# A change to a kernel

A Trainium2 kernel in Tile. Each change is traced through the code before it is run; then its result is given, and at the end why.

## The inputs

From the reference program:

~~~python
D_MODEL = 1024
BATCH = 1
SEQ = 512
DEPTH = 2
DA_HEADS = 4
DA_QK_DIM = 64
DA_V_DIM = 2 * DA_QK_DIM
DA_ROT_DIM = DA_QK_DIM // 4
ROPE_THETA = 500000.0
Q_BLOCK = 128
RET_HEADS = 4
RET_QK_DIM = 32
RET_V_DIM = 2 * RET_QK_DIM
RET_THETA = 10000.0
RET_CHUNK = 128
POOL_GROUPS = 4
POOL_DIM = 64
POOL_WINDOWS = (2, 4, 8, 16)
DA_WIDTH = DA_HEADS * DA_V_DIM
RET_WIDTH = RET_HEADS * RET_V_DIM
POOL_WIDTH = POOL_GROUPS * POOL_DIM
MIX_WIDTH = DA_WIDTH + RET_WIDTH + POOL_WIDTH
SPLIT_SIZES = (DA_HEADS * 2 * DA_QK_DIM, DA_HEADS * 2 * DA_QK_DIM, DA_WIDTH,
               RET_HEADS * RET_QK_DIM, RET_HEADS * RET_QK_DIM, RET_WIDTH, RET_WIDTH,
               POOL_WIDTH)
IN_WIDTH = 2560
D_FF = 2816
CONV_WIDTH = 3
EPS = 1e-6
HEAD_DIM = 64
N_HEADS_TOTAL = D_MODEL // HEAD_DIM
N_SB_HEADS = N_HEADS_TOTAL // 4
DIL_GROUPS = ((128, 1), (512, 4), (2048, 16))
N_DIL_GROUPS = len(DIL_GROUPS)
HEADS_PER_GROUP = (N_HEADS_TOTAL - N_SB_HEADS) // N_DIL_GROUPS
def setup_inputs(seed=0):
    out = dict(first_inputs(seed))
    for name, value in second_inputs(seed + 1).items():
        if name != "x":
            out[name + "_2"] = value
    return out
def setup_inputs(seed=0):
    import zlib
    import numpy as np
    out = dict(_drawn_inputs(seed))
    spreads = {}
    factors = {'norm_ffn1_2': 4.159, 'norm_mix_2': 3.731, 'norm_ffn2_2': 4.237}
    for name, (base, spread) in spreads.items():
        noise = np.random.default_rng([zlib.crc32(name.encode()), seed]).standard_normal(out[name].shape)
        drawn = base * np.exp(spread * noise) if base else spread * noise
        out[name] = __import__('jax').numpy.asarray(drawn.astype(out[name].dtype))
    for name, factor in factors.items():
        out[name] = (out[name] * factor).astype(out[name].dtype)
    return out
~~~

## The kernel

This version passes the check below. Parts that the changes do not touch are left out, as marked.

~~~python
import math
from contextlib import ExitStack
import ml_dtypes
import numpy as np
import concourse.bass as bass
import concourse.tile as tile
from concourse import mybir
from concourse._compat import with_exitstack
F32 = mybir.dt.float32
F32R = mybir.dt.float32r
BF = mybir.dt.bfloat16
AF = mybir.ActivationFunctionType
OP = mybir.AluOpType
AX = mybir.AxisListType.X
L = 2
D = 1024
T = 512
NT = T // 128
KD = D // 128
FF = 2816
KF = FF // 128
EPS = 1e-6
NEG = -1e30
CHUNK = 1024
MM3 = 640
STAGES = [(kind, l) for l in range(L) for kind in ("mix1", "mlp1")]
STAGES += [(kind, l) for l in range(L) for kind in ("ffn1", "mix2", "ffn2")]
MIX_ORDER = (4, 5, 0, 1, 2, 6, 7, 3)
N_CHUNKS = {"mix1": 20 + 8, "mlp1": 2 * KF + KF, "ffn1": 3 * KF, "ffn2": 3 * KF, "mix2": 40 + 4 + 8}
class Stream:
    def __init__(self, nc, raw_pool, split_pool, n_raw, n_split):
        self.nc, self.raw_pool, self.split_pool = nc, raw_pool, split_pool
        self.n_raw, self.n_split = n_raw, n_split
        self.specs, self.raw, self.parts = [], {}, {}
        self.loaded = self.split = self.taken = 0
        self.done = set()
        self.oldest = 0
    def load_ahead(self):
        while self.loaded < len(self.specs) and self.loaded - self.split < self.n_raw:
            t = self.raw_pool.tile([128, CHUNK], F32, name="wraw")
            self.nc.sync.dma_start(t, self.specs[self.loaded])
            self.raw[self.loaded] = t
            self.loaded += 1
    def split_ahead(self):
        while self.split < len(self.specs) and self.split - self.oldest < self.n_split:
            self.load_ahead()
            t = self.raw.pop(self.split)
            hi = self.split_pool.tile([128, CHUNK], F32R, name="whi")
            lo = self.split_pool.tile([128, CHUNK], F32R, name="wlo")
            self.nc.scalar.activation(hi, t, AF.Copy)
            self.nc.vector.tensor_sub(lo, t, hi.bitcast(F32))
            self.parts[self.split] = (hi, lo)
            self.split += 1
            self.load_ahead()
    def take(self):
        i = self.taken
        self.taken += 1
        self.split_ahead()
        return i, self.parts[i]
    def release(self, i):
        self.done.add(i)
        del self.parts[i]
        while self.oldest in self.done:
            self.done.remove(self.oldest)
            self.oldest += 1
        self.split_ahead()
class Background:
    def __init__(self):
        self.work, self.credit = [], 0.0
class Block:
    def __init__(self, tc, ctx, a, out):
        self.tc, self.nc, self.a, self.out = tc, tc.nc, a, out
        pool = lambda name, bufs=1, **kw: ctx.enter_context(tc.tile_pool(name=name, bufs=bufs, **kw))
# ... lines 74 to 87 left out
    def tick(self, ns):
        self.clock += ns
        while self.pending and self.pending[0][0] <= self.clock:
            self.pending.pop(0)[2]()
        self.run_soon()
        for b in (self.bg, self.side):
            b.credit += ns
            while b.work and b.credit > 0:
                b.credit -= self.step(b)
            if not b.work:
                b.credit = min(b.credit, 0.0)
    @staticmethod
    def step(b):
        try:
            return next(b.work[0])
        except StopIteration:
            b.work.pop(0)
            return 0.0
    def after(self, ns, f):
        self.soon.append((self.clock + ns, f))
    def run_soon(self, always=False):
        while self.soon and (always or self.soon[0][0] <= self.clock):
            self.soon.pop(0)[1]()
    def until(self, ready):
        self.forced = True
        while not ready():
            self.run_soon(True)
            for b in (self.bg, self.side):
                if b.work:
                    self.step(b)
        self.forced = False
    def drain(self):
        self.until(lambda: not self.bg.work and not self.side.work)
    def bank(self, tag, name):
        return self.psum.tile([128, 512], F32, name=name, tag=tag)
    def flip(self):
        self.dense_tag = "b" if self.dense_tag == "a" else "a"
    def split_to(self, hi, lo, src):
        self.nc.scalar.activation(hi, src, AF.Copy)
        self.nc.vector.tensor_sub(lo, src, hi.bitcast(F32))
    def rstd(self, out, ss, n):
        w = ss.shape[-1]
        self.nc.gpsimd.tensor_scalar(out, ss, 1.0 / n, EPS, op0=OP.mult, op1=OP.add)
        self.nc.gpsimd.tensor_tensor(out, out, self.mhalf[:, :w], op=OP.pow)
    def load_gain(self, src):
        g = self.gains.tile([128, D], F32, name="gain")
        self.nc.sync.dma_start(g, bass.AP(tensor=src.tensor, offset=src.offset, ap=[[0, 128], [1, D]]))
        return g
    def mm3a(self, ps, w, h, first, last):
        mm = self.nc.tensor.matmul
        mm(ps, w[0], h[0], start=first, stop=False)
        mm(ps, w[0], h[1], start=False, stop=False)
        mm(ps, w[1], h[0], start=False, stop=last)
    def mm3b(self, ps, h, w, first, last):
        mm = self.nc.tensor.matmul
        mm(ps, h[0], w[0], start=first, stop=False)
        mm(ps, h[0], w[1], start=False, stop=False)
        mm(ps, h[1], w[0], start=False, stop=last)
    def square_sum(self, acc, src, scale=1.0):
        s = self.sq.tile([128, 512], BF, name="sqs")
        self.nc.scalar.activation(s, src, AF.Square, scale=scale, accum_out=acc)
    def x_ready(self, t, n, ss):
        self.square_sum(ss[:, n:n + 1], self.X[:, t, n * 512:(n + 1) * 512])
    def new_h(self):
        self.H = (self.keep.tile([128, KD, T], F32R, name="h_hi"), self.keep.tile([128, KD, T], F32R, name="h_lo"))
    def x_rstd(self, ss):
        r = self.small.tile([128, 2], F32, name="rs")
        self.nc.gpsimd.tensor_add(r[:, 0:1], ss[:, 0:1], ss[:, 1:2])
        self.rstd(r[:, 1:2], r[:, 0:1], D)
        return r[:, 1:2]
    def scaled_rows(self, t, r, gain):
        parts = []
        for n in range(2):
            xn = self.small.tile([128, 512], F32, name="xn", bufs=4)
            self.nc.vector.scalar_tensor_tensor(xn, self.X[:, t, n * 512:(n + 1) * 512], r,
                                                gain[:, n * 512:(n + 1) * 512], op0=OP.mult, op1=OP.mult)
            parts.append(xn)
        return parts
    def to_h(self, t, parts, tag):
        nc = self.nc
        for n in range(2):
            p = self.psum.tile([128, 4, 128], F32, name="ph", tag=tag)
            for j in range(4):
                nc.tensor.transpose(p[:, j, :], parts[n][:, j * 128:(j + 1) * 128], self.ident)
            hi = self.H[0][:, 4 * n:4 * n + 4, t * 128:(t + 1) * 128]
            lo = self.H[1][:, 4 * n:4 * n + 4, t * 128:(t + 1) * 128]
            self.split_to(hi, lo, p)
    def later(self, ns, t, f):
        self.pending.append((self.clock + ns, t, f))
        self.pending.sort(key=lambda x: x[0])
    def flush(self, t):
        while True:
            i = next((i for i, x in enumerate(self.pending) if x[1] <= t), None)
            if i is None:
                return
            self.pending.pop(i)[2]()
    def fm(self, evacs, halves=False):
        tag = self.dense_tag
        blocks = []
        n = self.n_half if halves else 0
        if halves and n < len(evacs):
            self.fm(evacs[:n], True)
            return self.fm(evacs[n:])
        groups = [evacs] if halves else [[e] for e in evacs]
        for group in groups:
            got = []
            for e in group:
                if not halves:
                    got.append((self.st.take(), self.bank(tag, "pa"), e))
            if halves:
                for h in range(2):
                    self.flush(2 * h + 1)
                    for j, e in enumerate(group):
                        if h == 0:
                            got.append((self.st.take(), self.bank(tag, "pa"), e))
                        (i, w), ps, _ = got[j]
                        c = slice(h * 256, (h + 1) * 256)
                        self.fm_block(ps, w, c, 256)
                        if h == 1:
                            self.st.release(i)
                            got[j][2](ps)
            else:
                for (i, w), ps, e in got:
                    self.fm_block(ps, w, slice(0, 512), 512)
                    e(ps)
                    self.st.release(i)
    def fm_block(self, ps, w, c, n):
        for k in range(KD):
            wk = [x[:, k * 128:(k + 1) * 128] for x in w]
            self.mm3a(ps[:, c], wk, [x[:, k, c] for x in self.H], k == 0, k == KD - 1)
            self.tick(MM3 * n / 512)
    def tm(self, nk, width, rows, evac, tag, tail=0, opens=False):
        per = CHUNK // width
        n_chunks = nk // per
        head = max(0, n_chunks - tail)
        ps = [self.psum.tile([128, width], F32, name="pb", tag=tag) for _ in range(NT)]
        def one(w, k, t):
            j = k % per
            wk = [x[:, j * width:(j + 1) * width] for x in w]
            self.mm3b(ps[t], rows(k, t), wk, k == 0, k == nk - 1)
            self.tick(MM3 * width / 512)
        for c in range(head):
            i, w = self.st.take()
            for k in range(c * per, (c + 1) * per):
                for t in range(NT):
                    one(w, k, t)
            self.st.release(i)
        if head == n_chunks:
            for t in range(NT):
                evac(t, ps[t])
            return
        got = []
        for t in range(NT):
            if opens:
                self.flush(max(self.opened, t))
            for c in range(n_chunks - head):
                if t == 0:
                    got.append(self.st.take())
                i, w = got[c]
                for k in range((head + c) * per, (head + c + 1) * per):
                    one(w, k, t)
                if t == NT - 1:
                    self.st.release(i)
            evac(t, ps[t])
    def finish(self, nk, rows, gain, scale=None, post=None, final=False):
# ... lines 253 to 256 left out
        ss = [self.small.tile([128, 2], F32, name=f"ss{t}", tag="ss", bufs=8) for t in range(NT)]
        if post is not None:
            y0 = [None] * NT
            ys = [self.small.tile([128, 4], F32, name=f"ys{t}", tag="ss", bufs=8) for t in range(NT)]
        def part0(t, ps):
            if post is None:
                x = self.X[:, t, :512]
                nc.vector.scalar_tensor_tensor(x, ps, scale, x, op0=OP.mult, op1=OP.add)
                self.x_ready(t, 0, ss[t])
            else:
                y0[t] = ps
                self.square_sum(ys[t][:, 0:1], ps)
                nc.vector.tensor_mul(ps, ps, post[:, :512])
        def part1(t, ps):
# ... lines 271 to 278 left out
            def add():
                nc.vector.tensor_mul(ps, ps, post[:, 512:])
                for n, src in ((0, y0[t]), (1, ps)):
                    x = self.X[:, t, n * 512:(n + 1) * 512]
                    nc.vector.scalar_tensor_tensor(x, src, ys[t][:, 3:4], x, op0=OP.mult, op1=OP.add)
                def sums():
                    self.x_ready(t, 0, ss[t])
                    normed(t)
                self.later(1900, t, sums)
            self.later(1200, t, add)
        def normed(t):
            self.x_ready(t, 1, ss[t])
            r = self.x_rstd(ss[t])
            def rows_of_h():
                parts = self.scaled_rows(t, r, gain)
                if final:
                    for n in range(2):
                        nc.sync.dma_start(self.out[0, t * 128:(t + 1) * 128, n * 512:(n + 1) * 512], parts[n])
                else:
                    inside = t < (2 if post is not None else NT - 1)
                    self.later(1800 if inside else math.inf, t, lambda: self.to_h(t, parts, first))
            self.later(2300, t, rows_of_h)
# ... lines 301 to 303 left out
        self.tm(nk, 512, rows, part1, last, tail=3 if post is None else 4)
# ... lines 305 to 308 left out
    def begin(self, gain):
# ... lines 310 to 319 left out
        def sums(t):
            ss = self.small.tile([128, 2], F32, name="ss", tag="ss", bufs=8)
            for n in range(2):
                self.x_ready(t, n, ss)
            r[t] = self.x_rstd(ss)
        def scaled(t):
            rows[t] = self.scaled_rows(t, r[t], gain)
        def chain(t):
            sums(t)
            scaled(t)
        def turn(t):
            self.to_h(t, rows.pop(t), "b")
            if t == 1:
                self.st.n_split, self.opened = n_split, 1
# ... lines 334 to 344 left out
    def mlp(self, conv, next_gain, final, post=None):
        nc = self.nc
        hid = (self.phase.tile([128, KF, T], F32R, name="hid_hi"), self.phase.tile([128, KF, T], F32R, name="hid_lo"))
        acts = {}
        def put(f, h):
            nc.scalar.activation(hid[0][:, f], h, AF.Copy)
            nc.vector.tensor_sub(hid[1][:, f], h, hid[0][:, f].bitcast(F32))
        def swiglu(i, ps):
            f, up = divmod(i, 2)
            if not up:
                g = self.phase.tile([128, 512], F32, name="act", bufs=3)
                nc.scalar.activation(g, ps, AF.Silu)
                acts[f] = g
            else:
                g = acts.pop(f)
                nc.vector.tensor_mul(g, g, ps)
                put(f, g)
        def conv_gelu(i, ps):
            f, val = divmod(i, 2)
            cw, cb = conv
            c = self.phase.tile([128, 512], F32, name="cv", tag="act", bufs=3)
# ... lines 366 to 382 left out
    def mlp1(self, l, next_gain, final):
        nc, a = self.nc, self.a
        cw = self.phase.tile([128, 3, 2 * KF], F32, name="cw")
        cb = self.phase.tile([128, 2 * KF + 12], F32, name="cb")[:, :2 * KF]
        nc.sync.dma_start(cw, a["conv_w"][l])
        nc.sync.dma_start(cb, a["conv_b"][l])
        post = a["norm_mlp_post"][l]
        self.mlp((cw, cb), next_gain, final, post)
    def ffn(self, l, next_gain, final):
        self.mlp(None, next_gain, final)
    def scratch(self, name):
        return self.phase.tile([128, 512], F32, name=name, tag="scr", bufs=self.n_scr)
    def spare(self, name):
        return self.small.tile([128, 512], F32, name=name, tag="xn", bufs=4)
    def rope(self, out, ps, mask, cos, sin):
        nc = self.nc
        sh = self.scratch("sh")
        nc.vector.stream_shuffle(sh, ps, mask)
        nc.vector.tensor_mul(out, ps, cos)
        nc.gpsimd.tensor_mul(sh, sh, sin)
        nc.gpsimd.tensor_add(out, out, sh)
    ROPE16 = [i ^ 8 if i < 16 else i for i in range(32)]
    ROPE32 = [i ^ 16 for i in range(32)]
    def fm_parts(self, tag, bufs):
        return [self.phase.tile([128, T], F32R, name=f"{tag}_{s}", tag=tag, bufs=bufs) for s in ("hi", "lo")]
    def other_tag(self):
        self.bg_tag = "b" if self.dense_tag == "a" else "a"
    def load_masks(self, n):
        consts = BF_CONSTS[:n]
        w = sum(n for _, n in consts)
        t = self.phase.tile([128, w], BF, name="masks")
        self.nc.gpsimd.dma_start(t, self.a["c_bf"][:, :w])
        at = 0
        for name, width in consts:
            setattr(self, name, t[:, at:at + width])
            at += width
        return t
    def mix1(self, l, next_gain, final):
        nc, a, ph = self.nc, self.a, self.phase
# ... lines 422 to 425 left out
        rope_da = ph.tile([128, 2, T], F32, name="rope_da")
# ... lines 427 to 431 left out
        v_da = ph.tile([128, NT, 512], F32, name="v_da")
        vg = ph.tile([128, NT, 512], F32, name="vg")
        mix = {None: None}
        self.mix_tiles = [self.fm_parts("mix", 16)]
        small = ph.tile([128, 56], F32, name="small")
        cols, lam, share = small[:, :8], small[:, 8:16], small[:, 16:50].rearrange("p (c n) -> p c n", c=2)
        load(cols, a["mix_cols"][l])
        pw = ph.tile([128, 2, 128], F32, name="pw")
        rope_q, rope_k = [], []
        def late_loads():
            load = nc.gpsimd.dma_start
            self.load_masks(3)
            for src, tabs in (("c_rope_rq", rope_q), ("c_rope_rk", rope_k)):
                for j in range(2):
                    tabs.append(self.spare(src[2:] + str(j)))
                    load(tabs[j], a[src][:, j])
            nc.gpsimd.memset(pw, 0.0)
            for s in range(2):
                p = slice(64 * s, 64 * s + 64)
                load(pw[p, :, p], a["pool_w"][l, p])
            load(share, a["c_share"])
        post = a["norm_mix_post"][l]
        neglam = lam[:, 5:6]
        def lambdas():
            nc.vector.tensor_mul(lams[:, 0], lams[:, 0], lams[:, 1])
            nc.vector.tensor_mul(lams[:, 2], lams[:, 2], lams[:, 3])
            nc.vector.reduce_sum(lam[:, 0:1], lams[:, 0], axis=AX)
            nc.vector.reduce_sum(lam[:, 1:2], lams[:, 2], axis=AX)
            nc.scalar.activation(lam[:, 2:4], lam[:, 0:2], AF.Exp)
            nc.vector.tensor_sub(lam[:, 4:5], lam[:, 3:4], lam[:, 2:3])
            nc.vector.tensor_scalar(lam[:, 5:6], lam[:, 4:5], -lam_init, None, op0=OP.add)
            nc.vector.tensor_scalar(cols[:, 0:1], cols[:, 0:1], 1.0 - lam_init, None, op0=OP.mult)
        fm, u = {}, {}
        new_fm = lambda name, dt=F32: ph.tile([128, T], dt, name="fm" + name, tag="fm", bufs=10)
        def to_fm(name, mask, tab):
            def evac(ps):
                fm[name] = new_fm(name)
                self.rope(fm[name], ps, mask, *tab)
            return evac
        def to_parts(name, free):
            def evac(ps):
                raw = self.scratch("raw")
                self.rope(raw, ps, self.ROPE16, *rope_da)
                def split():
                    self.until(lambda: free in mix)
                    fm[name] = new_fm(name + "h", F32R), new_fm(name + "l", F32R)
                    self.split_to(*fm[name], raw)
                    fm[name, "at"] = self.clock
                self.after(4500, split)
            return evac
        def to_u(c):
            def evac(ps):
                self.until(lambda: ("scored", 1) in mix)
                u[c] = new_fm(f"u{c}")
                nc.scalar.activation(u[c], ps, AF.Copy)
            return evac
        def to_tm(dst):
            def evac(t, ps):
                nc.scalar.activation(dst[:, t], ps, AF.Copy)
            return evac
# ... lines 492 to 495 left out
        def to_vg(t, ps):
            nc.scalar.activation(vg[:, t, :256], ps[:, :256], AF.Copy)
            nc.scalar.activation(vg[:, t, 256:], ps[:, 256:], AF.Silu)
        self.tm(KD, 512, h_rows, to_vg, dense, tail=4, opens=True)
        late_loads()
        lambdas()
        self.tm(KD, 512, h_rows, to_tm(v_da), dense, tail=1)
# ... lines 503 to 511 left out
        def rows(k, t):
            k = MIX_ORDER[k]
            self.until(lambda: k in mix)
            return [x[:, t * 128:(t + 1) * 128] for x in mix[k]]
        self.finish(KD, rows, next_gain, post=post, final=final)
    def new_mix(self):
        return self.mix_tiles.pop() if self.mix_tiles else self.fm_parts("mix", 16)
    def diff_attention(self, fm, v, neglam, gcol, mix):
        nc = self.nc
        units = [(h, t) for h in range(4) for t in range(NT)]
        raw, e, at, rec, o, oms = {}, {}, {}, {}, {}, {}
        def scores(h, t):
            n = 128 * (t + 1)
            q, k = fm[f"q{h}"], fm[f"k{h}"]
            if t == 0:
                rec[h] = self.small.tile([128, NT, 2], F32, name="rec", bufs=4)
            st = self.small.tile([128, 8], F32, name="st")
# ... lines 529 to 547 left out
        def weigh(h, t):
            n = 128 * (t + 1)
            es, st = raw.pop((h, t))
            r = rec[h][:, t]
            nc.vector.reciprocal(r, st[:, 4:6])
            nc.vector.scalar_tensor_tensor(st[:, 6:7], r[:, 1:2], st[:, 4:5], neglam, op0=OP.mult, op1=OP.mult)
            x0, x1 = es[0][1], es[1][1]
            nc.vector.scalar_tensor_tensor(x0[:, :n], x1[:, :n], st[:, 6:7], x0[:, :n], op0=OP.mult, op1=OP.add)
            e[h, t] = x0
        def turn(h, t):
            n = 128 * (t + 1)
            x = e.pop((h, t))
            ps = self.bank(self.bg_tag, "pat")
            for b in range(t + 1):
                nc.tensor.transpose(ps[:, b * 128:(b + 1) * 128], x[:, b * 128:(b + 1) * 128], self.ident)
            y = self.scratch("at")
            nc.scalar.activation(y[:, :n], ps[:, :n], AF.Copy)
            at[h, t] = y
        def values(h, t):
            y = at.pop((h, t))
            if t == 0:
                o[h] = self.psum.tile([128, NT, 128], F32, name="po", tag=self.bg_tag)
                oms[h] = self.small.tile([128, 3, NT], F32, name="oms")
# ... lines 571 to 573 left out
            s = self.sq.tile([128, 512], BF, name="sqs")
# ... lines 575 to 578 left out
        def norm(h):
            m = oms.pop(h)
            nc.vector.tensor_mul(m[:, 2], m[:, 1], rec[h][:, :, 0])
            x = self.scratch("on").rearrange("p (t d) -> p t d", t=NT)
            nc.vector.tensor_mul(x, o.pop(h), m[:, 2, :, None].to_broadcast([128, NT, 128]))
            return x
        def store(h, x):
            ps = self.bank(self.bg_tag, "pot")
            for t in range(NT):
                nc.tensor.transpose(ps[:, t * 128:(t + 1) * 128], x[:, t], self.ident)
            mix[h] = self.new_mix()
            self.split_scaled(mix[h], ps, gcol)
# ... lines 591 to 612 left out
    def split_scaled(self, dst, ps, col):
        nc = self.nc
        nc.scalar.activation(dst[0], ps, AF.Identity, bias=0.0, scale=col)
        nc.vector.scalar_tensor_tensor(dst[1], ps, col, dst[0].bitcast(F32), op0=OP.mult, op1=OP.subtract)
    def retention(self, fm, vg, gcols, mix):
        nc = self.nc
        mm = nc.tensor.matmul
# ... lines 620 to 623 left out
        ps = self.bank(self.bg_tag, "pkt")
# ... lines 625 to 629 left out
        for h in range(4):
            p = slice(32 * h, 32 * h + 32)
            ps = self.psum.tile([128, NT, 128], F32, name="prs", tag=self.bg_tag)
# ... lines 633 to 640 left out
        for t in range(NT - 1):
            pst = self.psum.tile([128, 4, 64], F32, name="pst", tag=self.bg_tag)
            mm(pst, kt[:, t * 128:(t + 1) * 128], vg[:, t, :256], start=True, stop=True)
            x = self.phase.tile([128, 4, 64], F32, name="state", bufs=3)
# ... lines 645 to 653 left out
        xs = []
        for j in range(2):
            o = self.psum.tile([128, 2, 4, 64], F32, name="pr", tag=self.bg_tag)
            for t in (2 * j, 2 * j + 1):
# ... lines 658 to 660 left out
                if t > 0:
                    mm(o[:, t % 2], q[:, t * 128:(t + 1) * 128], state[t - 1], start=False, stop=True,
                       skip_group_check=True)
            ps = o.rearrange("p t h d -> p (t h) d")
            st = self.small.tile([128, 4, 8], F32, name="rst", bufs=2)
            nc.vector.reduce_sum(st[:, 0], ps, axis=AX, negate=True)
            nc.vector.tensor_scalar(st[:, 1], st[:, 0], 1.0 / 64, None, op0=OP.mult)
            x = self.scratch("rc").rearrange("p (g d) -> p g d", g=8)
            nc.vector.tensor_add(x, ps, st[:, 1, :, None].to_broadcast([128, 8, 64]))
            s = self.scratch("rsq").rearrange("p (g d) -> p g d", g=8)
            nc.gpsimd.tensor_mul(s, x, x)
            nc.vector.reduce_sum(st[:, 2], s, axis=AX)
            self.rstd(st[:, 3], st[:, 2], 64)
            nc.gpsimd.tensor_mul(s.rearrange("p (t h) d -> p t (h d)", t=2), x.rearrange("p (t h) d -> p t (h d)", t=2),
                                 sg[:, 2 * j:2 * j + 2])
            y = self.scratch("rn").rearrange("p (g d) -> p g d", g=8)
            nc.gpsimd.tensor_mul(y, s, st[:, 3, :, None].to_broadcast([128, 8, 64]))
            xs.append(y)
            if j == 1:
                mix["ret"] = True
            yield 2500
        yield 5000
        for c in range(2):
            ps = self.bank(self.bg_tag, "prt")
            for t in range(NT):
                src = xs[t // 2][:, 4 * (t % 2) + 2 * c:4 * (t % 2) + 2 * c + 2]
                nc.tensor.transpose(ps[:, t * 128:(t + 1) * 128], src.rearrange("p h d -> p (h d)"), self.ident)
            parts = self.new_mix()
            self.split_scaled(parts, ps, gcols[:, c:c + 1])
            mix[4 + c] = parts
            yield 1000
    def pooling(self, u, share, pw, gcols, mix):
        nc = self.nc
        upper = slice(64, 128)
        pooled = {}
        for c in (1, 0):
            x = u[c]
            for n in (1, 2, 4, 8)[:2 + 2 * c]:
                last = n == 2 * 4 ** c
                p = upper if last else slice(0, 128)
                y = self.scratch("pl")
                if last:
                    nc.scalar.activation(y[:64], x[:64], AF.Copy)
                nc.vector.tensor_copy(y[p, :n], x[p, :n])
                nc.gpsimd.tensor_add(y[p, n:], x[p, n:], x[p, :T - n])
# ... lines 706 to 713 left out
        for c in (1, 0):
            ps = self.bank(self.bg_tag, "ppy")
            nc.tensor.matmul(ps, pw[:, c], pooled[c], start=True, stop=True)
            parts = self.new_mix()
# ... lines 718 to 720 left out
    def mix2(self, l, next_gain, final):
        nc, a, ph = self.nc, self.a, self.phase
        self.n_scr = 9
        load = nc.gpsimd.dma_start
        masks = self.load_masks(len(BF_CONSTS))
        self.window_kq3 = masks[:, 384:768]
        self.other_tag()
        tri = ph.tile([128, 2, 128], F32R, name="tri")
        x = self.scratch("ld_tri")[:, :256].rearrange("p (a b) -> p a b", a=2)
        load(x, a["c_tri"])
        nc.vector.tensor_copy(tri, x)
        self.neg_tri, self.neg_ones = tri[:, 0], tri[:, 1]
        rope = ph.tile([128, 2, T], F32, name="rope")
        load(rope, a["c_rope16"])
        nc.scalar.preload_act_table_set("natural_log_exp_and_others")
        v = ph.tile([128, NT, 6, 3, 64], F32, name="v")
        nc.gpsimd.memset(v[:, :, :, 1], 1.0)
        v_sb = ph.tile([128, NT, 256], F32, name="v_sb")
        fm = {}
        new_fm = lambda name, dt=F32: ph.tile([128, T], dt, name="fm" + name, tag="fm", bufs=24)
        self.two = lambda name: (new_fm(name + "h", F32R), new_fm(name + "l", F32R))
        def dil(name):
            g = int(name[1]) // 2
            turned = lambda x: x.rearrange("p (i r) -> p i r", r=4) if g else x
            grouped = lambda x: x.rearrange("p (r i) -> p i r", r=4) if g else x
            def evac(ps):
                raw = new_fm("raw")
                self.rope(raw, ps, self.ROPE16, rope[:, 0], rope[:, 1])
                def split():
                    parts = self.two(name)
                    self.split_to(*[grouped(x) for x in parts], turned(raw))
                    fm[name] = parts
                    fm["at"] = self.clock
                self.after(5500, split)
            return evac
        def gate(j):
            def evac(ps):
                fm[f"g{j}"] = new_fm("g")
                nc.scalar.activation(fm[f"g{j}"], ps, AF.Sigmoid)
                for n in range(3 * (j - 12), 3 * (j - 11)):
                    nc.scalar.activation(fm[f"g{n}"], fm[f"g{n}"], AF.Sigmoid)
            return evac
        def plain(name, scale):
            def evac(ps):
                fm[name] = new_fm(name)
                nc.scalar.activation(fm[name], ps, AF.Copy, scale=scale)
            return evac
        def v_rows(g):
            def rows(k, t):
                return [self.tokens(x[:, k], g, t) for x in self.H]
            return rows
        def heads(ps):
            return ps.rearrange("p (a b d) -> p a b d", b=2, d=64)
        def to_v0_vsb(t, ps):
            nc.scalar.activation(v[:, t, 0:2, 0::2], heads(ps[:, :256]), AF.Copy)
            nc.scalar.activation(v_sb[:, t], ps[:, 256:], AF.Copy)
            fm["v", t] = True
        def to_v12(t, ps):
            nc.scalar.activation(v[:, t, 2:6, 0::2], heads(ps), AF.Copy)
            fm["w", t] = True
        o_dil, o_sb = {}, {}
        tag = self.dense_tag
        self.fm([plain("sq0", 0.125), plain("sk0", 1.0), plain("sq1", 0.125), plain("sk1", 1.0)], halves=True)
        self.bg.work.append(self.stick(fm, v_sb, o_sb))
        self.tm(KD, 512, v_rows(0), to_v0_vsb, tag, tail=1)
        self.fm([dil(n) for n in ("q0", "q2", "q4", "k0", "k2", "k4")])
        self.bg.work.append(self.dilated(0, fm, v, o_dil))
        self.tm(KD, 512, v_rows(1), to_v12, tag, tail=1)
        self.fm([dil(n) for n in ("q1", "q3", "q5", "k1", "k3", "k5")])
        self.bg.work.append(self.dilated(1, fm, v, o_dil))
        self.fm([plain(f"g{j}", 1.0) for j in range(12)])
        self.drain()
        self.fm([gate(j) for j in range(12, 16)])
        y, sums = [], []
        def split_sum():
            y.append(self.two("y"))
            self.split_to(*y[-1], sums.pop(0))
        for c in range(4):
            i, w = self.st.take()
            for j in range(2):
                n = 2 * c + j
                acc = []
                for s, src in enumerate((o_dil, o_sb)):
                    ps = self.bank(tag, "pp")
                    for k in range(2):
                        q = ((j * 2 + s) * 2 + k) * 128
                        self.mm3a(ps, [x[:, q:q + 128] for x in w], src[k], k == 0, k == 1)
                    g = fm.pop(f"g{8 * s + n}")
                    nc.vector.tensor_mul(g, g, ps)
                    acc.append(g)
                nc.gpsimd.tensor_add(acc[0], acc[0], acc[1])
                sums.append(acc[0])
                if n > 0:
                    split_sum()
# ... lines 815 to 817 left out
        rows = lambda k, t: [x[:, t * 128:(t + 1) * 128] for x in y[k]]
        self.finish(KD, rows, next_gain, scale=1.0, final=final)
    @staticmethod
    def tokens(x, g, t):
        return x[:, t::4] if g else x[:, t * 128:(t + 1) * 128]
    def dilated(self, half, fm, v, o_dil):
        nc = self.nc
        mm = lambda out, lhsT, rhs, start=True, stop=True: nc.tensor.matmul(out, lhsT, rhs, start=start, stop=stop,
                                                                            skip_group_check=True)
        names = [f"{a}{2 * g + half}" for a in "qk" for g in range(3)]
        rows = [slice(64 * s, 64 * s + 64) for s in range(2)]
        pair = self.window_kq[:, None, :].to_broadcast([128, 2, 256])
        while any(n not in fm for n in names):
# ... lines 831 to 833 left out
        mx = [self.small.tile([128, 3, 4], F32, name="mx", bufs=2) for _ in range(2)]
        def scored(ps, g, key, query):
            q, k = fm[f"q{2 * g + half}"], fm[f"k{2 * g + half}"]
            for j, (a, b) in enumerate(((0, 0), (0, 1), (1, 0))):
                for s, p in enumerate(rows):
                    mm(ps[s], k[a][p, key], q[b][p, query], j == 0, j == 2)
        def near(i):
            ps = [self.bank(self.bg_tag, "pst") for _ in rows]
            for b in (2 * i, 2 * i + 1):
                n = min(256, T - b * 128)
                at = (b % 2) * 256
                scored([x[:, at:at + n] for x in ps], 0, slice(b * 128, (b + 1) * 128), slice(b * 128, b * 128 + n))
            xs = []
            for s in range(2):
                x = self.scratch("es")
                if i == 0:
                    f = lambda a: a.rearrange("p (a b) -> p a b", a=2)
                    nc.vector.tensor_add(f(x), f(ps[s]), pair)
                else:
                    nc.vector.tensor_add(x[:, :384], ps[s][:, :384], self.window_kq3)
                xs.append(x)
            return xs
        def far(g, mask):
            ps = [self.psum.tile([128, 4, 128], F32, name="pst", tag=self.bg_tag) for _ in rows]
            for t in range(NT):
                c = slice(t * 128, (t + 1) * 128)
                scored([x[:, t] for x in ps], g, c, c)
            xs = []
            for s in range(2):
                x = self.scratch("es").rearrange("p (t i) -> p t i", t=4)
                nc.vector.tensor_add(x, ps[s], mask[:, None, :].to_broadcast([128, 4, 128]))
                xs.append(x)
            return xs
        def turned(blocks):
            ps = self.bank(self.bg_tag, "pm")
            for i, x in enumerate(blocks):
                nc.tensor.transpose(ps[:, i * 128:(i + 1) * 128], x, self.ident)
            return ps
        def far_max(s, g, x):
            ps = turned([x[:, t] for t in range(NT)])
            nc.vector.reduce_max(mx[s][:, g], ps.rearrange("p (t i) -> p t i", t=4), axis=AX)
        def maxima(s, g):
            ps = self.bank(self.bg_tag, "pmt")
            for t in range(NT):
                nc.tensor.transpose(self.tokens(ps, g, t), mx[s][:, g, t:t + 1].to_broadcast([128, 128]), self.ident)
            return ps
# ... lines 880 to 894 left out
        m = [self.spare("m") for _ in range(2)]
        of = lambda s, b, i: (x0 if b < 2 else x3)[s][:, (b % 2) * 256 + i * 128:(b % 2) * 256 + (i + 1) * 128]
        for s in range(2):
            ps = turned([of(s, 0, 1), of(s, 1, 0), of(s, 1, 1), of(s, 2, 0)])
# ... lines 899 to 903 left out
        for s in range(2):
            nc.scalar.activation(m[s], maxima(s, 1), AF.Copy)
        yield 1800
        for s in range(2):
            nc.vector.tensor_max(m[s], m[s], maxima(s, 0))
        yield 900
        tiles = []
        for s in range(2):
            mt = m[s].rearrange("p (i t) -> p t i", t=4)
            tiles.append([])
            for g, x in ((1, x1[s]), (2, x2[s])):
                nc.vector.tensor_sub(x, x, mt)
                nc.scalar.activation(x, x, AF.Exp, scale=0.125)
                tiles[s].append([(x[:, t], t, g, None) for t in range(NT)])
            for x, bs in ((x0[s], (0, 1)), (x3[s], (2, 3))):
                n = 0
                tiles[s].append([])
                for b in bs:
                    w = min(256, T - b * 128)
                    nc.vector.tensor_sub(x[:, n:n + w], x[:, n:n + w], m[s][:, b * 128:b * 128 + w])
                    tiles[s][-1].append((x[:, n:n + w], b, 0, slice(b * 128, b * 128 + w)))
                    n += w
                nc.scalar.activation(x[:, :n], x[:, :n], AF.Exp, scale=0.125)
            yield 2500
        while ("w", NT - 1) not in fm:
            yield 300
        den, num = self.spare("den"), self.spare("num")
        for s, p in enumerate(rows):
            po = self.bank(self.bg_tag, "pod")
            for i, tile_ in enumerate(tiles[s]):
                for j, (x, t, g, cols) in enumerate(tile_):
                    one = v[:, t, 2 * g + half, s:s + 2].rearrange("p a d -> p (a d)")
                    dst = po[:, cols] if g == 0 else self.tokens(po, g, t)
                    mm(dst, one, x, i == j == 0, True)
                yield 900
            nc.vector.tensor_copy(den[p], po[rows[1 - s]])
            nc.scalar.activation(num[p], po[p], AF.Copy)
            yield 600
        nc.vector.reciprocal(den, den)
        nc.vector.tensor_mul(num, num, den)
        o_dil[half] = self.two("od")
        self.split_to(*o_dil[half], num)
        yield 3500
    def stick(self, fm, v, o_sb):
        nc = self.nc
        mm = lambda out, lhsT, rhs, first: nc.tensor.matmul(out, lhsT, rhs, start=first, stop=True,
                                                            skip_group_check=True)
        part = lambda: self.phase.tile([128, T], F32R, name="ab", tag="scr", bufs=self.n_scr)
        def split(xs):
            got = []
            for x in xs:
                n = x.shape[-1]
                hi = part()
                nc.scalar.activation(hi[:, :n], x, AF.Copy)
                got.append((hi[:, :n], hi[:, n:2 * n] if 2 * n <= T else part()[:, :n]))
            yield 1300
            for x, (hi, lo) in zip(xs, got):
                nc.vector.tensor_sub(lo, x, hi.bitcast(F32))
            return got
        def stacked(h, wait):
            c, s = divmod(h, 2)
            p, other = slice(64 * s, 64 * s + 64), slice(64 - 64 * s, 128 - 64 * s)
            q, k = fm[f"sq{c}"][p], fm[f"sk{c}"][p]
            qh, ql, both = part(), part(), part()
            for to in (p, other):
                nc.scalar.activation(qh[to], q, AF.Copy)
            nc.scalar.activation(both[p], k, AF.Copy)
            yield wait
            for to in (p, other):
                nc.vector.tensor_sub(ql[to], q, qh[p].bitcast(F32))
            nc.vector.tensor_sub(both[other], k, both[p].bitcast(F32))
            return both, (qh, ql)
        ready = yield from stacked(0, 1500)
        yield 2500
        for h in range(4):
            c, s = divmod(h, 2)
            p = slice(64 * s, 64 * s + 64)
            k, qs = ready
            banks = [self.bank(self.bg_tag, "pz") for _ in range(3)]
            z = [banks[0], banks[1][:, :384], banks[2][:, :256], banks[2][:, 256:384]]
            for b in range(NT):
                mm(z[b][:, :128], self.ident_bf, self.strict_kq, b < 3)
                for q in qs:
                    mm(z[b], k[:, b * 128:(b + 1) * 128], q[:, b * 128:], False)
            x0, x1, x2 = [self.spare(f"sp{i}") for i in range(3)]
            sp = [x0, x1[:, :384], x2[:, :256], x1[:, 384:]]
            yield 700
            for b in range(NT):
                x = sp[b]
                nc.scalar.activation(x, z[b], AF.Abs)
                nc.scalar.activation(x, x, AF.Exp, scale=-1.0)
                nc.scalar.activation(x, x, AF.Ln, bias=1.0)
                yield 1200
                nc.vector.scalar_tensor_tensor(x, z[b], 0.0, x, op0=OP.max, op1=OP.add)
            yield 600
            parts = yield from split([sp[0], x1, sp[2]])
            parts.append([x[:, 384:] for x in parts[1]])
            parts[1] = [x[:, :384] for x in parts[1]]
            nc.vector.tensor_add(sp[2][:, 128:], sp[2][:, 128:], sp[3])
            nc.vector.tensor_add(sp[1][:, 128:], sp[1][:, 128:], sp[2])
            yield 1300
            past = yield from split([sp[1], sp[2]])
            yield 1300
            for b in range(NT):
                for x in parts[b]:
                    mm(z[b], self.neg_tri, x, False)
            for x in parts[3]:
                mm(z[2][:, 128:], self.neg_ones, x, False)
            yield 1000
            for b in range(2):
                for x in past[b]:
                    mm(z[b][:, 128:], self.neg_ones, x, False)
            w = []
            for b in range(NT):
                n = T - 128 * b
                x = self.scratch("sw")
                nc.scalar.activation(x[:, :n], z[b], AF.Exp)
                w.append(x[:, :n])
            yield 1500
            if h < 3:
                ready = yield from stacked(h + 1, 1500)
            yield 1500
            while ("v", NT - 1) not in fm:
                yield 300
            if s == 0:
                po = self.bank(self.bg_tag, "pos")
            for b in range(NT):
                mm(po[p, b * 128:], v[:, b, h * 64:(h + 1) * 64], w[b], b == 0)
            if s == 1:
                o_sb[c] = self.two("os")
                self.split_to(*o_sb[c], po)
            yield 1000
GAIN = {"mix1": "norm_mix_pre", "mlp1": "norm_mlp_pre", "ffn1": "norm_ffn1_2", "mix2": "norm_mix_2", "ffn2": "norm_ffn2_2"}
@with_exitstack
def body(ctx, tc, a, out, stages):
    nc = tc.nc
    B = Block(tc, ctx, a, out)
    for kind, l in stages:
        B.st.specs += [a["w_" + kind][l, i] for i in range(N_CHUNKS[kind])]
    B.ident = B.const.tile([128, 128], F32, name="ident")
    nc.sync.dma_start(B.ident, a["c_ident"])
    B.mhalf = B.const.tile([128, 32], F32, name="mhalf")
    nc.vector.memset(B.mhalf, -0.5)
    B.X = B.const.tile([128, NT, D], F32, name="X")
    gains = [a[GAIN[kind]][l] for kind, l in stages] + [a["norm_final_2"]]
    B.begin(gains[0])
    for i, (kind, l) in enumerate(stages):
        with tc.tile_pool(name=f"ph{i}", bufs=1) as B.phase:
            f = B.ffn if kind in ("ffn1", "ffn2") else getattr(B, kind)
            f(l, gains[i + 1], i == len(stages) - 1)
BF_CONSTS = [("ident_bf", 128), ("causal_qk", 128), ("keep_kq", 128), ("window_kq", 256), ("causal_kq", 128),
             ("resid_kq", 128), ("strict_kq", 128)]
def constants():
# ... lines 1057 to 1068 left out
    def rope(head, rot, theta):
# ... lines 1070 to 1075 left out
        for p in range(128):
            d = p % head
            if d < rot:
                tab[p, 0] = cos[d % half]
                tab[p, 1] = -sin[d % half] if d < half else sin[d % half]
        return tab.astype(np.float32)
    c["c_rope16"] = rope(64, 16, 500000.0)
# ... lines 1083 to 1087 left out
    share = np.zeros((128, 2, 17))
    for g, w in enumerate((2, 4, 8, 16)):
        share[64 * (g % 2):64 * (g % 2) + 64, g // 2] = 1.0 / np.minimum(np.arange(1, 18), w)
    c["c_share"] = share.astype(np.float32)
    return c
def tiles_a(w):
    n = w.shape[2] // 128
    return w.reshape(L, KD, 128, n, 128).transpose(0, 3, 2, 1, 4).reshape(L, n, 128, CHUNK)
def tiles_b(w, width):
    per = CHUNK // width
    k, n = w.shape[1] // (128 * per), w.shape[2] // width
    return w.reshape(L, k, per, 128, n, width).transpose(0, 4, 1, 3, 2, 5).reshape(L, n * k, 128, CHUNK)
def arrange(inp):
# ... lines 1101 to 1106 left out
    pair = lambda h: [fa[:, h:h + 1], fa[:, 4 + h:5 + h]]
    order = [tiles_b(w[:, :, 1792:2304], 512), tiles_b(w[:, :, 1024:1536], 512)]
    order += pair(0) + [fa[:, 12:14]] + pair(1) + pair(2) + pair(3) + [fa[:, 19:20], fa[:, 18:19]]
    w_out = inp["w_out"].reshape(L, KD, 128, D)[:, MIX_ORDER].reshape(L, D, D)
    a["w_mix1"] = np.concatenate(order + [tiles_b(w_out, 512)], axis=1)
    def pairs(g, u):
        return np.stack([tiles_a(g), tiles_a(u)], axis=2).reshape(L, 2 * KF, 128, CHUNK)
    up = inp["w_up"]
    a["w_mlp1"] = np.concatenate([pairs(up[:, :, :FF], up[:, :, FF:]), tiles_b(inp["w_down"], 512)], axis=1)
    for n in ("1", "2"):
        a["w_ffn" + n] = np.concatenate([pairs(inp[f"ffn{n}_w_gate_2"], inp[f"ffn{n}_w_up_2"]),
                                         tiles_b(inp[f"ffn{n}_w_down_2"], 512)], axis=1)
    w = inp["w_in_2"]
    fa, order = tiles_a(w), []
    take = lambda n: order.append(fa[:, n:n + 1])
    for n in (18, 20, 19, 21):
        take(n)
    order.append(tiles_b(np.concatenate([w[:, :, 1536:1792], w[:, :, 2816:3072]], axis=2), 512))
    for n in (0, 2, 4, 6, 8, 10):
        take(n)
    order.append(tiles_b(w[:, :, 1792:2304], 512))
    for n in (1, 3, 5, 7, 9, 11):
        take(n)
    for n in range(24, 40):
        take(n)
    both = np.stack([inp["w_proj_dil_2"], inp["w_proj_sb_2"]], axis=1).reshape(L, 2, 2, 128, 4, 2, 128)
    order.append(both.transpose(0, 4, 3, 5, 1, 2, 6).reshape(L, 4, 128, CHUNK))
    a["w_mix2"] = np.concatenate(order + [tiles_b(inp["w_out_2"], 512)], axis=1)
    cw = inp["conv_w"].reshape(L, 3, 2, KF, 128).transpose(0, 4, 1, 3, 2)
    a["conv_w"] = np.ascontiguousarray(cw).reshape(L, 128, 3, 2 * KF)
    cb = inp["conv_b"].reshape(L, 2, KF, 128).transpose(0, 3, 2, 1)
    a["conv_b"] = np.ascontiguousarray(cb).reshape(L, 128, 2 * KF)
    cols = np.zeros((L, 128, 8), np.float32)
# ... lines 1140 to 1147 left out
def kernel(**inputs):
    import concourse.bacc as bacc
    from concourse.bass_utils import run_bass_kernel_spmd
    arrays = arrange({k: np.asarray(v) for k, v in inputs.items()})
    nc = bacc.Bacc("TRN2", target_bir_lowering=False, num_devices=1)
    a = {name: nc.dram_tensor(name, x.shape, mybir.dt.from_np(x.dtype), kind="ExternalInput").ap()
         for name, x in arrays.items()}
    out = nc.dram_tensor("out", (1, T, D), F32, kind="ExternalOutput").ap()
    with tile.TileContext(nc) as tc:
        body(tc, a, out, STAGES)
    r = run_bass_kernel_spmd(nc, [arrays], core_ids=[0])
    return r.results[0]["out"]
~~~

## The check

Each version is built for the chip and then run in the instruction-level simulator with its race detector on. The run must end, and the outputs must be finite and agree with the reference within bounds. A version can fail by a data race, a semaphore race, a deadlock, NaN or inf, wrong values, a read of memory that it has not written, or a refusal by the build. The simulator fills memory that was never written with NaN and refuses most reads of bytes that still belong to an earlier tile. Tile gives a tile its slot at its first write; tiles of one tag take their slots in the order in which the code first writes them, while other ready work may be reordered; a deadlock over slots is found when the kernel is built.

## Change 1, to the kernel above

~~~diff
--- before.py
+++ after.py
@@ -735,9 +735,10 @@
         nc.scalar.preload_act_table_set("natural_log_exp_and_others")
         v = ph.tile([128, NT, 6, 3, 64], F32, name="v")
         nc.gpsimd.memset(v[:, :, :, 1], 1.0)
-        v_sb = ph.tile([128, NT, 256], F32, name="v_sb")
+        v_sb = {}
         fm = {}
         new_fm = lambda name, dt=F32: ph.tile([128, T], dt, name="fm" + name, tag="fm", bufs=24)
+        self.two_sums = lambda: new_fm("sums")
         self.two = lambda name: (new_fm(name + "h", F32R), new_fm(name + "l", F32R))
         def dil(name):
             g = int(name[1]) // 2
@@ -773,7 +774,11 @@
             return ps.rearrange("p (a b d) -> p a b d", b=2, d=64)
         def to_v0_vsb(t, ps):
             nc.scalar.activation(v[:, t, 0:2, 0::2], heads(ps[:, :256]), AF.Copy)
-            nc.scalar.activation(v_sb[:, t], ps[:, 256:], AF.Copy)
+            x = new_fm("vs", F32R).rearrange("p (h a d) -> p h a d", h=4, a=2)
+            src = ps[:, 256:].rearrange("p (h d) -> p h d", h=4)
+            nc.scalar.activation(x[:, :, 0], src, AF.Copy)
+            nc.vector.tensor_sub(x[:, :, 1], src, x[:, :, 0].bitcast(F32))
+            v_sb[t] = x
             fm["v", t] = True
         def to_v12(t, ps):
             nc.scalar.activation(v[:, t, 2:6, 0::2], heads(ps), AF.Copy)
@@ -783,9 +788,9 @@
         self.fm([plain("sq0", 0.125), plain("sk0", 1.0), plain("sq1", 0.125), plain("sk1", 1.0)], halves=True)
         self.bg.work.append(self.stick(fm, v_sb, o_sb))
         self.tm(KD, 512, v_rows(0), to_v0_vsb, tag, tail=1)
+        self.tm(KD, 512, v_rows(1), to_v12, tag, tail=1)
         self.fm([dil(n) for n in ("q0", "q2", "q4", "k0", "k2", "k4")])
         self.bg.work.append(self.dilated(0, fm, v, o_dil))
-        self.tm(KD, 512, v_rows(1), to_v12, tag, tail=1)
         self.fm([dil(n) for n in ("q1", "q3", "q5", "k1", "k3", "k5")])
         self.bg.work.append(self.dilated(1, fm, v, o_dil))
         self.fm([plain(f"g{j}", 1.0) for j in range(12)])
@@ -956,7 +961,7 @@
                 hi = part()
                 nc.scalar.activation(hi[:, :n], x, AF.Copy)
                 got.append((hi[:, :n], hi[:, n:2 * n] if 2 * n <= T else part()[:, :n]))
-            yield 1300
+            yield 1800
             for x, (hi, lo) in zip(xs, got):
                 nc.vector.tensor_sub(lo, x, hi.bitcast(F32))
             return got
@@ -1001,9 +1006,9 @@
             parts[1] = [x[:, :384] for x in parts[1]]
             nc.vector.tensor_add(sp[2][:, 128:], sp[2][:, 128:], sp[3])
             nc.vector.tensor_add(sp[1][:, 128:], sp[1][:, 128:], sp[2])
-            yield 1300
+            yield 2500
             past = yield from split([sp[1], sp[2]])
-            yield 1300
+            yield 2000
             for b in range(NT):
                 for x in parts[b]:
                     mm(z[b], self.neg_tri, x, False)
@@ -1013,26 +1018,42 @@
             for b in range(2):
                 for x in past[b]:
                     mm(z[b][:, 128:], self.neg_ones, x, False)
-            w = []
+            xs = [self.scratch("sw") for _ in range(3)]
+            w = [xs[0], xs[1][:, :384], xs[2][:, :256], xs[1][:, 384:]]
             for b in range(NT):
-                n = T - 128 * b
-                x = self.scratch("sw")
-                nc.scalar.activation(x[:, :n], z[b], AF.Exp)
-                w.append(x[:, :n])
+                nc.scalar.activation(w[b], z[b], AF.Exp)
+            yield 1300
+            hi, lo = [part() for _ in range(3)], [part() for _ in range(2)]
+            lo.append(hi[2][:, 256:])
+            for i, n in enumerate((512, 512, 256)):
+                nc.scalar.activation(hi[i][:, :n], xs[i][:, :n], AF.Copy)
             yield 1500
-            if h < 3:
-                ready = yield from stacked(h + 1, 1500)
+            for i, n in enumerate((512, 512, 256)):
+                nc.vector.tensor_sub(lo[i], xs[i][:, :n], hi[i][:, :n].bitcast(F32))
+            w = [[x[0], x[1][:, :384], x[2][:, :256], x[1][:, 384:]] for x in (hi, lo)]
             yield 1500
             while ("v", NT - 1) not in fm:
                 yield 300
+            po = self.bank(self.bg_tag, "pos")
+            for b in range(NT):
+                both = v[b][:, h].rearrange("p a d -> p (a d)")
+                for i in range(2):
+                    mm(po[:, b * 128:], both, w[i][b], i == b == 0)
+            if h < 3:
+                ready = yield from stacked(h + 1, 1300)
+            else:
+                yield 700
             if s == 0:
-                po = self.bank(self.bg_tag, "pos")
-            for b in range(NT):
-                mm(po[p, b * 128:], v[:, b, h * 64:(h + 1) * 64], w[b], b == 0)
+                sums = self.two_sums()
+            other = slice(64 - 64 * s, 128 - 64 * s)
+            nc.scalar.activation(sums[p], po[other], AF.Copy)
+            yield 700
+            nc.vector.tensor_add(sums[p], sums[p], po[p])
             if s == 1:
+                yield 700
                 o_sb[c] = self.two("os")
-                self.split_to(*o_sb[c], po)
-            yield 1000
+                self.split_to(*o_sb[c], sums)
+            yield 700
 GAIN = {"mix1": "norm_mix_pre", "mlp1": "norm_mlp_pre", "ffn1": "norm_ffn1_2", "mix2": "norm_mix_2", "ffn2": "norm_ffn2_2"}
 @with_exitstack
 def body(ctx, tc, a, out, stages):
@@ -1122,9 +1143,9 @@
     for n in (18, 20, 19, 21):
         take(n)
     order.append(tiles_b(np.concatenate([w[:, :, 1536:1792], w[:, :, 2816:3072]], axis=2), 512))
+    order.append(tiles_b(w[:, :, 1792:2304], 512))
     for n in (0, 2, 4, 6, 8, 10):
         take(n)
-    order.append(tiles_b(w[:, :, 1792:2304], 512))
     for n in (1, 3, 5, 7, 9, 11):
         take(n)
     for n in range(24, 40):
~~~

### Trace

1. Hunks in order.
 - mix2 setup: `v_sb` changes from a `[128, NT, 256]` F32 tile to a dict, and `self.two_sums` is added (tag "fm", 24 slots).
 - `to_v0_vsb`: a new F32R "vs" tile on tag "fm" per t, one ScalarE and one VectorE write.
 - `tm(... v_rows(1), to_v12 ...)` moves before the first six `dil`.
 - `split` and stick: yields change.
 - stick's weights: three `scratch("sw")` plus five `part()` tiles (tag "scr", 9 slots), one `po` bank per head, hi/lo matmuls, and `sums`.
 - `arrange`: `tiles_b(w[:, :, 1792:2304], 512)` moves up.

2. Does the weight stream still match? New code takes four `sq/sk` chunks, four for v0 (nk 8, per 2), four for v1, six, six, sixteen. `order` now gives 4, the concatenated tiles_b (4), tiles_b 1792:2304 (4), then 0,2,..10, then 1,3,..11, then 24..39. The total stays at 40. Matched by the `arrange` hunk.

3. Moved v1 block. `to_v12` writes `v[:, t, 2:6, 0::2]`, disjoint from `0:2` and from the memset of index 1. Its readers wait on `("w", NT - 1)`. Its four banks need v0's four evacuations, all earlier in the code. No wait was attached to the old position except the one through `fm`.

4. "vs" layout. `new_fm("vs", F32R)` is 512 = h 4 × a 2 × d 64. `x[:, :, 0]` and `src` are both [128,4,64]; the sub writes `x[:, :, 1]` from one PSUM operand and one SBUF operand, so the one-PSUM-input limit of VectorE holds. Every byte of the tile is written. `v[b][:, h]` is [128,2,64], contiguous, flattened to 128 columns: 0..63 hi, 64..127 lo. The key `v_sb[t]` is set before `fm["v", t] = True`, and stick waits for `("v", NT - 1)`.

5. Weights by hand. b=0 writes xs[0] 512, b=1 xs[1][:384], b=2 xs[2][:256], b=3 xs[1][384:] (128). The widths agree with z[b]: 512, 384, 256, 128. The copies read 512, 512, 256: all written. `lo[2] = hi[2][:, 256:]` is 256 wide and matches the third sub; the third copy fills only `hi[2][:, :256]`, so nothing is overwritten. In w, b=2 takes `lo[2][:, :256]`, the whole slice, and b=3 takes `lo[1][:, 384:]`. No unwritten column is read.

6. Matmuls. `both` is F32R and w is F32R, each produced by an instruction with an F32R output, so no operand type is mixed. Out `po[:, b*128:]` has 512-128b columns on 128 partitions, equal to w[i][b]. `i == b == 0` holds only at b=0, i=0, which is issued first and spans all 512 columns and all four quadrants. The Trainium skill's PSUM page says such a first matmul clears the bits of the bank in the quadrants written and that later ones add. At i=1, b=0 it adds; at b=3 it adds to columns 384..511. Rows 0..63 hold vhi·(whi+wlo), rows 64..127 vlo·(whi+wlo). All good.

7. Summation. s=0: p=0:64, other=64:128; `sums[0:64] = po[64:128]`, then plus po[0:64]. s=1: `sums[64:128] = po[0:64]`, then plus po[64:128]. Each is hi+lo of head 2c+s in the rows where the old code put it. `split_to(*o_sb[c], sums)` comes only at s=1, after both halves. Is reading one partition half and writing another a problem? ScalarE already does it in `stacked` (`qh[to]` from `q`), and VectorE does it from PSUM in `den[p]`; the add has a single SBUF input, so the hazard of two SBUF inputs in different quadrants is absent. ScalarE and VectorE share the bank but the add depends on the copy through `sums[p]`.

8. Names. `other` in stick is assigned before use; `both`, `hi`, `lo` inside `stacked` and `split` are their own locals. `self.two_sums` is set in mix2 before the generator starts. `sums` is taken at s=0 and survives in the generator to s=1.

9. PSUM slots on the bg tag. Per head: three z banks plus `po`, four, as before when `po` spanned two heads. `po` is read before the next head's banks are written in code. The pool's `bufs` line is left out, but the peak does not rise.

10. "scr" slots, 9. Both splits hold 5+3=8; the matmuls reading them are all issued before the first "sw" write. New peak: xs 3 + hi 3 + lo 2 = 8; one rope `sh` beside it makes 9. Do the next `stacked` tiles (3) overlap? They come after the `po` matmuls, which are the last readers of the hi and lo tiles, and after the `tensor_sub` writes of lo, which are the last readers of the three xs. First writes: xs 0,1,2, hi 0,1,2, lo 0,1. Fits.

11. "fm" slots, 24, the riskiest. Rough clock from the start of v0: v0 ends at 20.5 us, v1 41.0, dil half 0 71.7, dil half 1 102.4. A stick head is now about 22.2 to 22.9 us, plus 4 at the start; heads start at 4, 26.2, 49.1, 71.3 and stick ends near 93.6. Near 87.4 (split of q3): vs 4, os0 2, sums 1, half 0 parts 12, q1 2, raw q3, raw q5, plus q3's new 2 = 25, one above 24. Does this lock?

12. The blocked write is the lo part of q3. Slots held by "vs" are freed by head 3's `po` matmuls near 90.8, later in code. Those need exp, hi, lo in "scr" and one bank, and no new "fm" tile: `sums` of c=1 was first written in head 2, and `two("os")` comes after them. Step 10 gives them scratch room even with one `sh` held. Raw q3 also has its writers done. So other ready work reaches the release and the block ends: a stall, not a cycle.

13. Later points. At os1 (about 93): 12+2+1+6+raw k1+2 = 24. At k1's split (97.7): os 4, half 0 12, q1/q3/q5 6, two raws, 2 new = 26 unless dilated(0) has scored. Its q0/k0 are released by the matmuls of `near(0)` and `near(1)`, needing four bg banks and no "fm" tile, giving four slots. The intermediate yields are left out, but that release does not rest on them. At the gates: os 4 + od 4 + 16 gates = 24 with "vs" and "sums" dead, the same as before; y's two tiles follow the death of g8 and g9.

14. Space: 4 KiB of `v_sb` leaves, and nothing is added outside existing tags. Longer yields alter issue order only; Tile places the waits. Numerics: w and v are now hi/lo pairs, all four products kept, close to the fp32 product.

15. Weighing. No wrong index, unwritten byte, illegal operand or uncovered start flag appears. The riskiest new access is the four "vs" tiles living in the 24-slot tag until head 3; it is closed by the `mm(po[:, b * 128:], both, w[i][b], ...)` line, which needs no new "fm" tile. The remaining doubt is a slot cycle through the left-out parts of dilated. The forecast is a pass.

Verdict before the run: it passes the check (chance of passing: 84 in 100).

### Result

The version deadlocked.

~~~text
DeadlockException: Deadlock detected!
Tile fmq3l_12806 (needed by I-12808, InstTensorTensor from kernel.py::127) is waiting for a slot of tag 'fm' of pool 'ph5' (bufs=24); all of that tag's slots are held by fmk0h_12542, fmk0l_12543, fmk2h_12625, fmk2l_12626, fmk4h_12681, fmk4l_12682, fmosh_12304, fmosl_12305, fmq0h_12361, fmq0l_12362, fmq1h_12741, fmq1l_12742, fmq2h_12419, fmq2l_12420, fmq3h_12805, fmq4h_12472, fmq4l_12473, fmraw_12725, fmraw_12789, fmsums_12582, fmvs_11928, fmvs_11938, fmvs_11958, fmvs_11985.
Tile wraw_12861 (needed by I-12862, InstDMACopy from kernel.py::41) is waiting for a slot of tag 'wraw' (without tag= or offset=, a tile's tag is its name) of pool 'wraw' (bufs=3); all of that tag's slots are held by wraw_12675, wraw_12735, wraw_12799.
If the tiles on a line above must be live at the same time, raise bufs= for their tag or give some of them another tag.
  line 1177, in kernel: with tile.TileContext(nc) as tc:
~~~

## Trying a fix

Step 11 counted it: `fmq3l_12806` is the 25th `fm` tile against `bufs=24`; four are `fmvs`. Step 12's escape fails: their release, which follows I-12808 in code, was not reached. A repair supplies a slot; two fit the 4 KiB that the old `v_sb` left.

~~~diff
--- before.py
+++ after.py
@@ -738,5 +738,5 @@
         v_sb = {}
         fm = {}
-        new_fm = lambda name, dt=F32: ph.tile([128, T], dt, name="fm" + name, tag="fm", bufs=24)
+        new_fm = lambda name, dt=F32: ph.tile([128, T], dt, name="fm" + name, tag="fm", bufs=26)
         self.two_sums = lambda: new_fm("sums")
         self.two = lambda name: (new_fm(name + "h", F32R), new_fm(name + "l", F32R))
~~~

With 26 slots `q3l` fits as the 25th, and head 3's `po` matmuls free the `vs` tiles before q5's split. Two slots of 2 KiB equal the removed `v_sb`, so the space total is unchanged. The next peak is k1's split at 26; k3's split then needs `dilated(0)` to have scored a group, which rests on left-out yields but is likely. Scratch stays at nine of nine. A pass is expected. Chance of passing: 77 in 100.

The patched version passed the check.

The run confirms that 26 slots carry the check to its end; it does not show which later peak came closest, and the patched version was not run on a chip. The patch cures the fault for the check, adds no ordering, keeps the whole change and gives up the 4 KiB that `v_sb` left. k1's split is counted at exactly 26; what `dilated(0)` frees by k3's split was guessed from left-out lines.

## Why change 1 failed

The rule comes from the statement of the check and the message: a tile needs a slot at its first write, and first writes within a tag follow the code. So the live tiles are to be counted in code order.

Half 0's twelve parts cannot go early: `tick` steps only `b.work[0]`, so `dilated(0)` waits behind `stick`. Why the scheduler could not reach the release of `vs` is not named. Likely the blocked `tensor_sub` holds up later VectorE work, head 3's `tensor_sub(lo[i], ...)` included; the full `wraw` slots fit that.

Before the change `v_sb` was a tile of its own and took no slot of `fm`, there was no `sums` tile, and the shorter yields let `stick` finish earlier on the kernel's clock.

On a chip. The build stops while the instructions are being ordered, so no program exists and nothing reaches a chip.

On a chip. The build stops while the instructions are being ordered, so no program exists and nothing reaches a chip.

The trace in hindsight. Step 11 was right: its count met exactly the tile that the build refused. Step 12 then closed it with "a stall, not a cycle". That assumed that the scheduler can pass a blocked VectorE write and run everything head 3 still needs. Step 12 itself put the release "later in code", and `nc.vector.tensor_sub(lo[i], ...)` stands on the same engine as the blocked write; its independence was never shown.

Step 13 used the same argument for k1's split, 26 tiles against 24 with the release left to `near`. Its "that release does not rest on them" does not hold, because the left-out yields help to decide whether `near` is written before or after that split. The patched version has room for that count. Step 14's "Longer yields alter issue order only" missed that issue order decides slots here. Step 15 repeated step 12's error with "it is closed by" and placed the doubt in the left-out parts of dilated, though the printed lines held it.

To carry over. When a change puts longer-lived tiles into a shared tag or lengthens the yields before their last reader, count the live tiles at each first write in code order; if the count passes `bufs` and the release is written later, treat it as a deadlock unless each instruction up to the release is shown free of the blocked one, its engine included.
